# A change to a kernel

A Trainium2 kernel in raw Bass. Each change is traced through the code before it is run; then its result is given, and at the end why.

## The inputs

From the reference program:

~~~python
D_MODEL = 1024
BATCH = 1
SEQ = 1024
DEPTH = 1
DEC_BATCH = 1
DEC_SEQ = 2048
PAST_LEN = 128
N_META = 16
GRID_W = 64
Q_BLOCK = 128
ROPE_THETA = 10000.0
NORM_EPS = 1e-6
GQA_HEADS = 8
GQA_KV_HEADS = 2
GQA_HEAD_DIM = 64
GQA_WIDTH = GQA_HEADS * GQA_HEAD_DIM
MLA_HEADS = 8
MLA_Q_RANK = 256
MLA_KV_RANK = 128
MLA_NOPE_DIM = 64
MLA_ROPE_DIM = 32
MLA_V_DIM = 64
MLA_QK_DIM = MLA_NOPE_DIM + MLA_ROPE_DIM
MLA_WIDTH = MLA_HEADS * MLA_V_DIM
D_MIX = GQA_WIDTH + MLA_WIDTH
IN_SPLITS = (GQA_HEADS * GQA_HEAD_DIM,
             GQA_KV_HEADS * GQA_HEAD_DIM,
             GQA_KV_HEADS * GQA_HEAD_DIM,
             MLA_Q_RANK,
             MLA_KV_RANK,
             MLA_ROPE_DIM)
D_IN = 512 + 128 + 128 + 256 + 128 + 32
IN_SPLIT_POINTS = (512, 640, 768, 1024, 1152)
N_GROUPS = 4
EXPERTS_PER_GROUP = 8
N_EXPERTS = N_GROUPS * EXPERTS_PER_GROUP
TOP_K = 2
D_EXPERT = 256
MOE_BLOCK = 128
kernel_name = "hymba_gqa_mla_hier_moe_encoder"
~~~

The reference program's inputs, by name, type and shape:

~~~text
x_prompt: float32 [1, 1024, 1024]
x_sample: float32 [1, 2048, 1024]
meta_tokens: float32 [16, 1024]
norm_mix_g: float32 [1, 1024]
w_in: float32 [1, 1024, 1184]
gqa_q_norm_g: float32 [1, 64]
gqa_k_norm_g: float32 [1, 64]
mla_q_norm_g: float32 [1, 256]
mla_kv_norm_g: float32 [1, 128]
w_mla_q_up: float32 [1, 256, 768]
w_mla_kv_up: float32 [1, 128, 1024]
gqa_out_norm_g: float32 [1, 512]
mla_out_norm_g: float32 [1, 512]
w_out: float32 [1, 1024, 1024]
norm_ffn_g: float32 [1, 1024]
w_router_group: float32 [1, 1024, 4]
b_router_group: float32 [1, 4]
w_router_expert: float32 [1, 1024, 32]
b_router_expert: float32 [1, 32]
w_expert_gate: float32 [1, 32, 1024, 256]
w_expert_up: float32 [1, 32, 1024, 256]
w_expert_down: float32 [1, 32, 256, 1024]
norm_final_g: float32 [1024]
~~~

## The kernel

This version passes the check below. Parts that the changes do not touch are left out, as marked.

~~~python
import numpy as np
import concourse.bass as bass
from concourse import mybir
from contextlib import ExitStack
F32 = mybir.dt.float32
F32R = mybir.dt.float32r
I32 = mybir.dt.int32
U32 = mybir.dt.uint32
ALU = mybir.AluOpType
ACT = mybir.ActivationFunctionType
AX = mybir.AxisListType
P = 128
D = 1024
KC = D // P
SEQ, DEC_SEQ, META = 1024, 2048, 16
TOK = SEQ + DEC_SEQ
KEYS = TOK + META
TILES = TOK // P
SUP = 4
W = SUP * P
EPS = 1e-6
GH, GKV, GD = 8, 2, 64
MH, QR, KVR, ND, RD, VD = 8, 256, 128, 64, 32, 64
QKD = ND + RD
D_IN = 1184
ZG = 3
ZW = 396
D_PAD = ZG * ZW
ZQ, ZK, ZV, ZCQ, ZCKV, ZKR = 0, 512, 640, 768, 1024, 1152
GSCALE = GD ** -0.5
# ... lines 31 to 38 stand in the diff
BLOCKS_SURE = 2 * TOK // P
assert (2 * TOK + E * (P - 1)) // P < BLOCKS
def stage_project(nc, t):
    BT = 2
    BW = BT * P
    ROUNDS = TILES // (2 * BT)
    TR = 1056
    with ExitStack() as ctx:
        def sb(name, shape, dt=F32):
            return ctx.enter_context(nc.sbuf_tensor("a_" + name, shape, dt))
        def ps(name, shape):
            return ctx.enter_context(nc.psum_tensor("a_" + name, shape, F32))
        def sem(name):
            return ctx.enter_context(nc.semaphore("a_" + name))
        w_hi = sb("w_hi", [P, KC, D_PAD], F32R)
        w_lo = sb("w_lo", [P, KC, D_PAD], F32R)
# ... lines 55 to 57 left out
        ident = sb("ident", [P, P])
# ... lines 59 to 80 left out
        tA = sb("tA", [P, 4, GD])
# ... lines 82 to 89 stand in the diff
        vst_m = sb("vst_m", [P, BT, MH, VC])
        SIZES = [("qk_hi", 2 * 5 * BW), ("qk_lo", 2 * 5 * BW), ("mk_hi", 4 * BW), ("mk_lo", 4 * BW),
# ... lines 92 to 94 left out
        at = {}
# ... lines 96 to 100 left out
        mk_hi, mk_lo, qn_hi, qn_lo = [at[n].rearrange("p (a n) -> p a n", a=4) for n in ("mk_hi", "mk_lo", "qn_hi", "qn_lo")]
        qr_hi, qr_lo = [at[n].rearrange("p (a n) -> p a n", a=2) for n in ("qr_hi", "qr_lo")]
        trin = at["trin"].rearrange("p (s n) -> p s n", s=2)
        w_raw = stage[:, 0:KC * D_PAD].rearrange("p (c n) -> p c n", c=KC)
        psX = ps("psX", [P, 2, 512])
# ... lines 106 to 125 left out
        stored_m = sem("stored_m")
# ... lines 127 to 133 stand in the diff
            if B is None:
# ... lines 135 to 141 stand in the diff
            return [(1, 1), (0, 0), (0, 1), (1, 0)][k]
# ... lines 143 to 154 left out
        def _(sp):
# ... lines 156 to 159 left out
            def load_tab(T, s):
# ... lines 161 to 167 stand in the diff
                    p = slice(2 * kv * GD, 2 * kv * GD + 2 * GD)
                    out += [(t["KGH"][p, kc].rearrange("(d r) n -> r d n", d=2),
# ... lines 170 to 209 stand in the diff
                sp.wait_ge(tr_done, U + 1)
                sp.sem_inc(carrier, 1)
                sp.wait_ge(v_copied, U + 1)
                sp.sem_inc(carrier, 1)
# ... lines 214 to 280 left out
        def wait_stored_m(engine, B):
            if B is not None:
                engine.wait_ge(stored_m, 16 * META_M + 16 * STORES_M * B)
        @block.gpsimd
        def _(pool):
# ... lines 286 to 300 stand in the diff
                    T = 4 * g + 1 + k
# ... lines 302 to 309 left out
        def _(act):
# ... lines 311 to 345 left out
            def mla_out(B):
                units = FIRST if B is None else FULL
                wait_stored_m(act, B)
                for u, (kind, j) in enumerate(units):
# ... lines 350 to 354 left out
                    pair = slice(2 * j, 2 * j + 2)
                    if kind == "n":
                        nc.scalar.activation(qn_hi[:, pair, :].bitcast(F32R), two, ACT.Copy, scale=MSCALE).then_inc(mla_a, 1)
                    elif kind == "k" and B is None:
                        nc.scalar.activation(mk_hi[:, pair, P:P + META].bitcast(F32R), two[:, :, 0:META], ACT.Copy).then_inc(mla_a, 1)
                    elif kind == "k":
# ... lines 361 to 367 stand in the diff
            x_stats(0, 0)
# ... lines 369 to 398 left out
        def _(dve):
# ... lines 400 to 459 left out
            def mla_out(B):
# ... lines 461 to 465 left out
                for u, (kind, j) in enumerate(units):
# ... lines 467 to 469 left out
                    dve.wait_ge(mla_psum, past(B, "vknrs") + u + 1)
                    if kind in BY_ACT:
# ... lines 472 to 483 stand in the diff
                    elif kind == "n":
                        i = nc.vector.scalar_tensor_tensor(qn_lo[:, pair, :].bitcast(F32R), two, MSCALE, qn_hi[:, pair, :],
# ... lines 486 to 491 left out
            def mla_rope_out():
# ... lines 493 to 497 left out
                nc.vector.tensor_tensor(qr_lo[:, :, :].bitcast(F32R), qr_lo[:, :, :], qr_hi[:, :, :],
# ... lines 499 to 504 stand in the diff
            dve.wait_ge(setup, 16 * 6)
# ... lines 506 to 606 left out
def stage_attend(nc, t, mix, mix_loaded):
    with ExitStack() as ctx:
        def sb(name, shape, dt=F32):
            return ctx.enter_context(nc.sbuf_tensor("b_" + name, shape, dt))
        def ps(name, shape):
# ... lines 612 to 645 stand in the diff
        acc = ps("acc", [P, W])
        psO = ps("psO", [P, 2, W])
        psT = ps("psT", [P, 512])
# ... lines 649 to 651 left out
        ld_s = [sem("sample_loaded0"), sem("sample_loaded1")]
        ld_p = [sem("prompt_loaded0"), sem("prompt_loaded1")]
        s_psum = sem("s_psum")
# ... lines 655 to 660 stand in the diff
        ot_ready = sem("ot_ready")
# ... lines 662 to 665 left out
        m_psum = sem("m_psum")
        m_free = sem("m_free")
        nmx_ready = sem("nmx_ready")
        row_made = sem("row_made")
        row_loaded = sem("row_loaded")
        pool_carrier = sem("pool_carrier")
# ... lines 672 to 678 stand in the diff
                for c, (kc, kn, vc) in enumerate(ch):
                    ITEMS.append((qc, kc, kn, vc, c == 0, c == len(ch) - 1))
                BLOCKS_END.append((len(ITEMS) - 1, qc))
        NI = len(ITEMS)
        NB = len(BLOCKS_END)
# ... lines 684 to 694 stand in the diff
        UNIT_AT = {}
        calm = [j for j in range(R, R + SPAN) if j - 7 not in END_OF and ITEMS[j - DEN_LAG][2] != META]
# ... lines 697 to 721 stand in the diff
        def o_store(engine, h, b):
            engine.wait_ge(o_ready, h * NB + b + 3)
            if engine is not nc.scalar:
                engine.sem_inc(carrier, 1)
            qc = BLOCKS_END[b][1]
            engine.dma_start(t["O"].rearrange("(j p) c -> p j c", p=P)[:, qc // P:qc // P + SUP, bass.ds(h * VD, VD)],
                             ost[:, b % 2, :, :]).then_inc(o_stored[b % 2], 16)
        def over_heads(engine, head):
            def pair(i, lasts):
# ... lines 731 to 742 stand in the diff
                if part == "s":
                    q, k, sm = slice(SEQ, TOK), slice(SAMPLE, KT), ld_s[s]
                else:
                    q, k, sm = slice(0, SEQ), slice(0, SAMPLE), ld_p[s]
                def dma(dst, src):
                    sp.dma_start(dst.bitcast(F32), src).then_inc(sm, 16)
                if gqa:
# ... lines 750 to 756 left out
                    vh = i
                else:
# ... lines 759 to 764 left out
                    dma(k0[s][0:ND, k], t["KMH"][rk, k])
                    dma(k0[s][ND:QKD + 1, k], t["KRH"][:, k])
# ... lines 767 to 779 stand in the diff
                sp.dma_start(dst.bitcast(F32).rearrange("o (a b) -> o a b", b=P), nmxT[:, :].bitcast(F32)).then_inc(row_loaded, 16)
                sp.wait_ge(row_loaded, 16 * n + 16)
                sp.sem_inc(carrier, 1)
            sp.dma_start(ident[:, :], t["ident"]).then_inc(ident_loaded, 16)
            sp.wait_ge(cleared, 1)
            for s in range(2):
                load(s, 0, s, True, "s")
# ... lines 787 to 793 stand in the diff
                    return
                more = not isinstance(h, int) or h + 2 < HEADS
                kind = gqa if not isinstance(h, int) else h + 2 < GH
# ... lines 797 to 800 left out
                if more:
                    sp.wait_ge(pv_done, h * NI + NI + NP)
                    sp.sem_inc(carrier, 1)
                    load(h + 2, i + 1, s, kind, "p")
                o_store(sp, h, NB - 1)
            over_heads(sp, head)
# ... lines 807 to 840 stand in the diff
                for name in ("U2", "H2"):
                    act.dma_start(t[name][0:P, c * 256:c * 256 + 256], zeros[:, :]).then_inc(cleared_rows, 16)
# ... lines 843 to 848 stand in the diff
                        o_store(act, h, END_OF[j - 9])
                if not last:
# ... lines 851 to 857 left out
            for b in range(2):
                act.wait_ge(o_stored[b], 16 * (HEADS * NB // 2 + 1))
            act.wait_ge(cleared_rows, 2 * 16 * (D // 256))
# ... lines 861 to 880 stand in the diff
                dve.wait_ge(den_done, (h - GH) * NI + j + NP)
# ... lines 882 to 888 stand in the diff
# ... lines 889 to 892 left out
# ... lines 893 to 907 stand in the diff
                    dve.wait_ge(row_loaded, 16 * n)
                nc.vector.tensor_copy(nmxT[:, :], psT[0:TILES, 0:P])
# ... lines 910 to 931 left out
            nc.vector.tensor_tensor(pair_id[:, :], ident[:, 0:VD], ident[:, VD:2 * VD], ALU.add)
            nc.vector.memset(p_hi[:, :, :].bitcast(F32), 0.0)
# ... lines 934 to 944 stand in the diff
            finish(0)
            row(0, 0)
            dve.sem_inc(den_done, NP)
# ... lines 948 to 969 left out
        def _(pe):
            def qk(h, s, gqa, j):
                qc, kc, kn, _, _, _ = ITEMS[j]
# ... lines 973 to 980 left out
            def pv_hi(h, s, gqa, j):
                _, _, kn, vc, first, _ = ITEMS[j]
                b = BLOCK_OF[j]
# ... lines 984 to 992 stand in the diff
                else:
                    nc.tensor.matmul(psO[:, b % 2, :], v[s][:, vc, BOTH], p, start=first, stop=False)
            def pv_lo(h, s, gqa, j):
# ... lines 996 to 1004 stand in the diff
# ... lines 1005 to 1007 left out
                    i.then_inc(pv_done, 1)
                    return
# ... lines 1010 to 1023 stand in the diff
                nc.tensor.transpose(psT[0:TILES, 0:P], nmx[:, :], ident[:, :]).then_inc(t_psum, 1)
            def o_turn(h, b, u, gqa):
                pe.wait_ge(ot_ready, h * NB + b + 3)
                pe.wait_ge(t_free, u + 1)
                if not gqa:
                    pe.wait_ge(den_done, (h - GH) * NI + BLOCKS_END[b][0] + 1 + NP)
                for c in range(SUP):
                    cc = slice(c * P, c * P + P)
                    if gqa:
# ... lines 1033 to 1039 stand in the diff
            pe.sem_inc(o_ready, 2)
            pe.sem_inc(m_free, MB)
            pe.sem_inc(ot_ready, 2)
            pe.sem_inc(t_free, 1)
# ... lines 1044 to 1052 stand in the diff
                qk(0, 0, True, j)
# ... lines 1054 to 1056 left out
                    pv_lo(0, 0, True, j - LO_LAG)
# ... lines 1058 to 1064 stand in the diff
                i1 = i + s
                for j in range(R, NI):
                    qk(h, s, gqa, j)
# ... lines 1068 to 1073 stand in the diff
                    for u in units[1:]:
                        unit_of(h, i1, s, nxt, u)
# ... lines 1076 to 1080 left out
                for j in range(R):
# ... lines 1082 to 1089 left out
                    elif not last:
                        pv_lo(h + 1, 1 - s, nxt, j - LO_LAG)
# ... lines 1092 to 1098 stand in the diff
            return ctx.enter_context(nc.sbuf_tensor("c_" + name, shape, dt))
        def ps(name, shape):
            return ctx.enter_context(nc.psum_tensor("c_" + name, shape, F32))
        def sem(name):
# ... lines 1103 to 1111 stand in the diff
        b_r = sb("b_r", [NR, 1])
# ... lines 1113 to 1132 left out
        psY = ps("psY", [P, 2, 512])
# ... lines 1134 to 1140 stand in the diff
        x_loaded = [sem("x_loaded0"), sem("x_loaded1")]
        ostd_ready, orr_ready, os_ready = sem("ostd_ready"), sem("orr_ready"), sem("os_ready")
        oT_psum, oT_ready, hi_ready, lo_ready = sem("oT_psum"), sem("oT_ready"), sem("hi_ready"), sem("lo_ready")
# ... lines 1144 to 1164 left out
        def _(sp):
            def load_o(T, s):
                sp.dma_start(o[:, s, :], t["O"][bass.ds(T * P, P), :]).then_inc(o_loaded[s], 16)
            def load_x(T, s):
# ... lines 1169 to 1175 stand in the diff
            sp.dma_start(g_ffn[:, :], t["g_ffn"]).then_inc(small_loaded, 16)
# ... lines 1177 to 1197 left out
        def _(act):
# ... lines 1199 to 1217 left out
            def h_stats(T, s):
# ... lines 1219 to 1221 left out
                act.drain()
# ... lines 1223 to 1231 stand in the diff
            act.wait_ge(eps_ready, 1)
# ... lines 1233 to 1247 left out
        def _(dve):
# ... lines 1249 to 1281 left out
            def l_out(T):
                dve.wait_ge(l_psum, T + 1)
# ... lines 1284 to 1290 stand in the diff
            dve.drain()
            dve.wait_ge(mix_loaded, 16 * len(MIX_PARTS))
# ... lines 1293 to 1398 left out
        def sb(name, shape, dt=F32):
            return ctx.enter_context(nc.sbuf_tensor("r_" + name, shape, dt))
        def sem(name):
            return ctx.enter_context(nc.semaphore("r_" + name))
# ... lines 1403 to 1407 left out
        ones = sb("ones", [P, P])
        tok = sb("tok", [P, N])
        cols = sb("cols", [P, P])
# ... lines 1411 to 1432 left out
        both = sb("both", [P, N * E])
        total = sb("total", [P, N * E])
        before = sb("before", [P, N + 1, E])
# ... lines 1436 to 1439 left out
        base = sb("base", [P, N * E])
# ... lines 1441 to 1458 left out
        psT = ctx.enter_context(nc.psum_tensor("r_psT", [P, 2, 512], F32))
# ... lines 1460 to 1626 left out
        def sb(name, shape, dt=F32):
            return ctx.enter_context(nc.sbuf_tensor("e_" + name, shape, dt))
        def ps(name, shape):
            return ctx.enter_context(nc.psum_tensor("e_" + name, shape, F32))
        def sem(name):
            return ctx.enter_context(nc.semaphore("e_" + name))
        HC = DE // P
        HK = KC // 2
        ident = sb("ident", [P, P])
# ... lines 1636 to 1648 left out
        psX = ps("psX", [P, 2, 512])
# ... lines 1650 to 1665 left out
        carrier, pool_carrier = sem("carrier"), sem("pool_carrier")
# ... lines 1667 to 1871 left out
def stage_combine(nc, t):
    with ExitStack() as ctx:
        def sb(name, shape, dt=F32):
            return ctx.enter_context(nc.sbuf_tensor("f_" + name, shape, dt))
        def sem(name):
            return ctx.enter_context(nc.semaphore("f_" + name))
# ... lines 1878 to 1948 left out
def layouts(i):
# ... lines 1950 to 1952 left out
    rows = lambda a: np.broadcast_to(a, (P,) + a.shape)
    meta = np.zeros((P, D), f)
# ... lines 1955 to 1967 left out
        return np.repeat(co, 2, axis=1), np.stack([-si, si], axis=2).reshape(len(pr), rot)
# ... lines 1969 to 1972 left out
    cm, sm = angles(pr, pc, RD)
    rope_rows = np.concatenate([cg, sg, cm, sm], axis=1)
    rope_cols = np.stack([np.tile(a.T * f(MSCALE), (P // RD, 1))[:, P:] for a in (cm, sm)])
# ... lines 1976 to 1982 stand in the diff
        "w_vup": kv[:, :, ND:].reshape(KVR, MH * VD),
# ... lines 1984 to 1997 left out
SCRATCH = {
# ... lines 1999 to 2009 stand in the diff
# ... lines 2010 to 2019 left out
~~~

## The check

Each version is built for the chip and then run in the instruction-level simulator with its race detector on. The run must end, and the outputs must be finite and agree with the reference within bounds. A version can fail by a data race, a semaphore race, a deadlock, NaN or inf, wrong values, a read of memory that it has not written, or a refusal by the build. The simulator fills memory that was never written with NaN and refuses most reads of bytes that still belong to an earlier tile.

## Change 1, to the kernel above

~~~diff
--- before.py
+++ after.py
@@ -31,8 +31,7 @@
 MSCALE = QKD ** -0.5
 PAIRS = GH // 2
 NV = PAIRS + MH
-VC = 2 * VD
-KCOLS = KEYS + META
+VC = VD + 1
 G, EPG, E = 4, 8, 32
 DE = 256
 BLOCKS = 80
@@ -82,8 +81,8 @@
         qn = sb("qn", [P, 640])
         qs = sb("qs", [P, 640])
         kr_tmp = sb("kr_tmp", [P, 2 * RD])
-        kr = sb("kr", [P, 2, BW], F32R)
-        kr_hi, kr_lo = kr[0:RD + 1], kr[64:64 + RD]
+        kr_hi = sb("kr_hi", [RD + 1, 2, BW], F32R)
+        kr_lo = sb("kr_lo", [RD, 2, BW], F32R)
         cqT = sb("cqT", [P, 2, BW])
         ckvT = sb("ckvT", [P, BW])
         vst_g = sb("vst_g", [P, 2, BT, PAIRS, VC])
@@ -127,7 +126,7 @@
         carrier, pool_carrier = sem("carrier"), sem("pool_carrier")
         FULL = [("v", 0), ("v", 1), ("k", 0), ("k", 1), ("n", 0), ("n", 1), ("r", 0), ("s", 0)]
         FIRST = [("v", 1), ("k", 0), ("k", 1)]
-        BY_ACT, BY_DVE = "vkn", "vknrs"
+        BY_ACT, BY_DVE = "vkn", "knrs"
         def count(units, kinds):
             return sum(kind in kinds for kind, _ in units)
         def past(B, kinds):
@@ -135,7 +134,7 @@
                 return 0
             return count(FIRST, kinds) + B * count(FULL, kinds)
         STORES_T, STORES_M = 9, 7
-        META_T, META_M = 13, 5
+        META_T, META_M = 7, 3
         LAST = TILES
         block = ctx.enter_context(nc.Block())
         def place(k):
@@ -161,7 +160,11 @@
                 sp.dma_start(tab[:, s, :], t["rope_rows"][bass.ds(T * P, P), :]).then_inc(tab_loaded[s], 16)
             def load_cols(B):
                 sp.dma_start(colc[:, :, :], t["rope_cols"].rearrange("k p n -> p k n")[:, :, bass.ds(B * BW, BW)]).then_inc(col_loaded, 16)
-            def keys_t(b, c, n, kc):
+            def store_t(B, b):
+                meta = B is None
+                c = slice(P, P + META) if meta else slice(0, BW)
+                n = META if meta else BW
+                kc = bass.ds(0, META) if meta else bass.ds(B * BW + META, BW)
                 out = []
                 for kv in range(GKV):
                     r = slice(GD * kv, GD * kv + GD)
@@ -170,40 +173,35 @@
                              qk_hi[r, b, 4, c].unsqueeze(1).broadcast_to([GD, 2, n])),
                             (t["KGL"][2 * kv:2 * kv + 2, 0:GD, kc].rearrange("d r n -> r d n"),
                              qk_lo[r, b, 4, c].unsqueeze(1).broadcast_to([GD, 2, n]))]
-                return out + [(t["KRH"][:, kc], kr_hi[:, b, c].bitcast(F32)), (t["KRL"][:, kc], kr_lo[:, b, c].bitcast(F32))]
-            def keys_m(c, kc):
-                return [(t[name].rearrange("(j p) n -> p j n", p=P)[:, :, kc], tile[:, :, c])
-                        for name, tile in (("KMH", mk_hi), ("KML", mk_lo))]
-            def store_t(B, b):
+                out += [(t["KRH"][:, kc], kr_hi[:, b, c].bitcast(F32)), (t["KRL"][:, kc], kr_lo[:, b, c].bitcast(F32))]
                 g = slice(0, PAIRS * VC)
-                if B is None:
-                    c = slice(P, P + META)
-                    out = keys_t(b, c, META, bass.ds(0, META)) + keys_t(b, c, META, bass.ds(META + TOK, META))
-                    out += [(t["V"][bass.ds(0, META), g], vst_g[0:META, b, 1, :, :].rearrange("p h c -> p (h c)"))]
+                if meta:
+                    out += [(t["V"][kc, g], vst_g[0:META, b, 1, :, :].rearrange("p h c -> p (h c)"))]
                 else:
-                    kc, qc = bass.ds(B * BW + META, BW), bass.ds(B * BW, BW)
-                    out = keys_t(b, slice(0, BW), BW, kc)
+                    qc = bass.ds(B * BW, BW)
                     out += [(t["QGH"].rearrange("(j p) n -> p j n", p=P)[:, :, qc], qk_hi[:, b, 0:4, :]),
                             (t["QGL"].rearrange("(j p) n -> p j n", p=P)[:, :, qc], qk_lo[:, b, 0:4, :]),
                             (t["V"][kc, g].rearrange("(j p) c -> p j c", p=P),
                              vst_g[:, b, :, :, :].rearrange("p j h c -> p j (h c)"))]
-                assert len(out) == (META_T if B is None else STORES_T)
+                assert len(out) == (META_T if meta else STORES_T)
                 for o, i in out:
                     sp.dma_start(o, i).then_inc(stored_t[b], 16)
             def store_m(B):
+                meta = B is None
+                c = slice(P, P + META) if meta else slice(0, BW)
+                kc = bass.ds(0, META) if meta else bass.ds(B * BW + META, BW)
+                out = [(t[name].rearrange("(j p) n -> p j n", p=P)[:, :, kc], tile[:, :, c])
+                       for name, tile in (("KMH", mk_hi), ("KML", mk_lo))]
                 g = slice(PAIRS * VC, NV * VC)
-                if B is None:
-                    c = slice(P, P + META)
-                    out = keys_m(c, bass.ds(0, META)) + keys_m(c, bass.ds(META + TOK, META))
-                    out += [(t["V"][bass.ds(0, META), g], vst_m[0:META, 1, :, :].rearrange("p h c -> p (h c)"))]
+                if meta:
+                    out += [(t["V"][kc, g], vst_m[0:META, 1, :, :].rearrange("p h c -> p (h c)"))]
                 else:
-                    kc, qc = bass.ds(B * BW + META, BW), bass.ds(B * BW, BW)
-                    out = keys_m(slice(0, BW), kc)
+                    qc = bass.ds(B * BW, BW)
                     out += [(t[name].rearrange("(j p) n -> p j n", p=P)[:, :, qc], tile[:, :, :])
                             for name, tile in (("QNH", qn_hi), ("QNL", qn_lo), ("QRH", qr_hi), ("QRL", qr_lo))]
                     out += [(t["V"][kc, g].rearrange("(j p) c -> p j c", p=P),
                              vst_m[:, :, :, :].rearrange("p j h c -> p j (h c)"))]
-                assert len(out) == (META_M if B is None else STORES_M)
+                assert len(out) == (META_M if meta else STORES_M)
                 for o, i in out:
                     sp.dma_start(o, i).then_inc(stored_m, 16)
             def batch_t(U, B, b):
@@ -286,15 +284,13 @@
             def v_copy(T, s, b, j):
                 pool.wait_ge(z_ready, 3 * T + 2)
                 pool.sem_inc(pool_carrier, 1)
-                src = z[:, s, ZV:ZCQ].rearrange("p (h c) -> p h c", c=VD)
                 for copy in range(2):
-                    nc.gpsimd.tensor_copy(vst_g[:, b, j, copy:PAIRS:2, VD:VC].bitcast(F32R), src)
-                pool.drain()
-                for copy in range(2):
-                    i = nc.gpsimd.tensor_tensor(vst_g[:, b, j, copy:PAIRS:2, 0:VD].bitcast(F32R), src,
-                                                vst_g[:, b, j, copy:PAIRS:2, VD:VC], ALU.subtract)
+                    i = nc.gpsimd.tensor_copy(vst_g[:, b, j, copy:PAIRS:2, 0:VD],
+                                              z[:, s, ZV:ZCQ].rearrange("p (h c) -> p h c", c=VD))
                 i.then_inc(v_copied, 1)
             pool.sem_inc(stored_t[0], 16)
+            nc.gpsimd.memset(vst_g[:, :, :, :, :], 1.0)
+            pool.drain()
             v_copy(0, 0, 1, 1)
             def body(g, first, last):
                 for k in range(4):
@@ -361,7 +357,7 @@
                         nc.scalar.activation(mk_hi[:, pair, :].bitcast(F32R), two, ACT.Copy).then_inc(mla_a, 1)
                     else:
                         r = META if B is None else P
-                        nc.scalar.activation(vst_m[0:r, j, :, VD:VC].bitcast(F32R),
+                        nc.scalar.activation(vst_m[0:r, j, :, 0:VD],
                                              bank[0:r, :].rearrange("p (h c) -> p h c", c=VD), ACT.Copy).then_inc(mla_a, 1)
             act.wait_ge(consts, 1)
             xt_round(0, 0)
@@ -472,12 +468,7 @@
                         dve.wait_ge(mla_a, acts)
                     two = psX[:, u % 2, :].rearrange("p (a n) -> p a n", a=2)
                     pair = slice(2 * j, 2 * j + 2)
-                    if kind == "v":
-                        r = META if B is None else P
-                        i = nc.vector.tensor_tensor(vst_m[0:r, j, :, 0:VD].bitcast(F32R),
-                                                    psX[0:r, u % 2, :].rearrange("p (h c) -> p h c", c=VD),
-                                                    vst_m[0:r, j, :, VD:VC], ALU.subtract)
-                    elif kind == "k":
+                    if kind == "k":
                         c = slice(P, P + META) if B is None else slice(0, BW)
                         src = two[:, :, 0:META] if B is None else two
                         i = nc.vector.tensor_tensor(mk_lo[:, pair, c].bitcast(F32R), src, mk_hi[:, pair, c], ALU.subtract)
@@ -499,6 +490,7 @@
                                         ALU.subtract).then_inc(mla_rope, 1)
             nc.vector.memset(eps[:, :], EPS).then_inc(consts, 1)
             nc.vector.memset(kr_hi[RD:RD + 1, :, :].bitcast(F32), 1.0)
+            nc.vector.memset(vst_m[:, :, :, :], 1.0)
             dve.drain()
             xt_lo(0, 0)
             x_rstd(0, 0)
@@ -612,34 +604,34 @@
             return ctx.enter_context(nc.psum_tensor("b_" + name, shape, F32))
         def sem(name):
             return ctx.enter_context(nc.semaphore("b_" + name))
-        PROMPT, SAMPLE, META_S = META, META + SEQ, META + TOK
-        KT = KCOLS
+        PROMPT, SAMPLE = META, META + SEQ
+        KT = KEYS
         q0 = [sb(f"q0_{s}", [P, TOK], F32R) for s in range(2)]
         q1 = [sb(f"q1_{s}", [P, TOK], F32R) for s in range(2)]
         k0 = [sb(f"k0_{s}", [P, KT], F32R) for s in range(2)]
         k1 = [sb(f"k1_{s}", [P, KT], F32R) for s in range(2)]
-        v = [sb(f"v_{s}", [P, TILES, VC + 1], F32R) for s in range(2)]
-        v_meta = [sb(f"v_meta_{s}", [P, VC + 1], F32R) for s in range(2)]
-        REST, ROUNDED, BOTH = slice(0, VD), slice(VD, VC + 1), slice(0, VC)
+        v = [sb(f"v_{s}", [P, TILES, 2 * VD + 1], F32R) for s in range(2)]
+        v_raw = sb("v_raw", [P, TILES + 1, VD])
+        v_meta = [sb(f"v_meta_{s}", [P, 2 * VD + 1], F32R) for s in range(2)]
+        REST, HIGH, ROUNDED, BOTH = slice(0, VD), slice(VD, 2 * VD), slice(VD, 2 * VD + 1), slice(0, 2 * VD)
         M_HI, M_LO = slice(0, META), slice(32, 32 + META)
         ident = sb("ident", [P, P])
         pair_id = sb("pair_id", [P, VD])
         ones = sb("ones", [P, 1])
         zeros = sb("zeros", [P, 256])
-        NP = 6
+        NP = 5
         MB = 2
         prob = sb("prob", [P, NP, W])
         p_hi = sb("p_hi", [P, NP, W], F32R)
         p_lo = sb("p_lo", [P, NP, W], F32R)
         oT = sb("oT", [P, 2, W])
-        accS = sb("accS", [P, 2, W])
+        accS = sb("accS", [P, W])
         rden = sb("rden", [P, SUP])
         ost = sb("ost", [P, 2, SUP, VD])
-        CUT_S, CUT_P = [414, 414, 412, 412, 412], [348, 346, 346]
-        assert sum(CUT_S) == META + DEC_SEQ and sum(CUT_P) == META + SEQ
-        mx_s = sb("mx_s", [P, DEC_SEQ // P, len(CUT_S)])
-        mx_p = sb("mx_p", [P, SEQ // P, len(CUT_P)])
+        mx_s = sb("mx_s", [P, DEC_SEQ // P, 4])
+        mx_p = sb("mx_p", [P, SEQ // P, 2])
         nmx = sb("nmx", [P, TILES])
+        nmx_m = sb("nmx_m", [P, TILES])
         nmxT = sb("nmxT", [TILES, P], F32R)
         psS = ps("psS", [P, 2, W])
         psM = ps("psM", [P, MB, 512])
@@ -655,6 +647,7 @@
         p_ready = sem("p_ready")
         lo_ready = sem("lo_ready")
         lo_ready_dve = sem("lo_ready_dve")
+        v_rounded, v_ready = sem("v_rounded"), sem("v_ready")
         den_done = sem("den_done")
         meta_lo_ready = sem("meta_lo_ready")
         pv_done = sem("pv_done")
@@ -672,7 +665,7 @@
         carrier = sem("carrier")
         ITEMS = []
         BLOCKS_END = []
-        for base, n, k_at, meta_at in ((SEQ, DEC_SEQ, SAMPLE, META_S), (0, SEQ, PROMPT, 0)):
+        for base, n, k_at, meta_at in ((SEQ, DEC_SEQ, SAMPLE, 0), (0, SEQ, PROMPT, 0)):
             for qc in range(base, base + n, W):
                 ch = [(k_at + c * P, P, (base + c * P) // P) for c in range(n // P)]
                 ch.insert(1, (meta_at, META, TILES))
@@ -684,11 +677,10 @@
         END_OF = {j: b for b, (j, _) in enumerate(BLOCKS_END)}
         SAMPLE_LAST = BLOCKS_END[DEC_SEQ // W - 1][0]
         BLOCK_OF = [sum(e < j for e, _ in BLOCKS_END) for j in range(NI)]
-        UNITS = []
-        for first, tiles, at, cuts in ((SEQ // P, DEC_SEQ // P, SAMPLE, CUT_S), (0, SEQ // P, 0, CUT_P)):
-            for i in range(tiles):
-                UNITS += [(first + i, at + sum(cuts[:u]), cuts[u], u) for u in range(len(cuts))]
+        UNITS = [(SEQ // P + i, SAMPLE + u * 512, u) for i in range(DEC_SEQ // P) for u in range(4)]
+        UNITS += [(i, PROMPT + u * 512, u) for i in range(SEQ // P) for u in range(2)]
         NU = len(UNITS)
+        NM = NU + 1
         R = 6
         HI_LAG, LO_LAG, SPLIT_LAG, DEN_LAG = 2, 4, 2, 3
         SPAN = 70
@@ -697,25 +689,35 @@
         for u in range(NU):
             UNIT_AT.setdefault(calm[u * len(calm) // NU], []).append(u)
         FINISH_AT, ROW_AT = R + SPAN, R + SPAN + 3
+        POOL_EVERY = 8
+        V_AT = {16: slice(8, 16), 22: slice(16, 24), 40: slice(0, 8)}
         META_ITEM = [kn == META for _, _, kn, _, _, _ in ITEMS]
         NKEY = META_ITEM.count(False)
+        ON_POOL = [j for j in range(24, NI - 3) if j % POOL_EVERY == 0 and not META_ITEM[j]]
+        POOL_GQA, DVE_GQA = len(ON_POOL), NKEY - len(ON_POOL)
+        def on_pool(gqa, j):
+            return not gqa or j in ON_POOL
         def rest_of(h, j, gqa):
             n = META_ITEM[:j].count(False) + 1
-            return (lo_ready_dve, h * NKEY + n) if gqa else (lo_ready, (h - GH) * NKEY + n)
+            if not gqa:
+                return lo_ready, GH * POOL_GQA + (h - GH) * NKEY + n
+            before = sum(k < j for k in ON_POOL)
+            if j in ON_POOL:
+                return lo_ready, h * POOL_GQA + before + 1
+            return lo_ready_dve, h * DVE_GQA + n - before
         NUSE = NB + 1
         ROW_USE = sum(j + 6 < ROW_AT for j, _ in BLOCKS_END)
         assert all(j + 7 != ROW_AT for j, _ in BLOCKS_END)
         HEADS = GH + MH
         def loads_seen(i, gqa, part):
-            per_gqa, per_mla = (7, 9) if part == "s" else (9, 11)
+            per_gqa, per_mla = (7, 9) if part == "s" else (8, 10)
             if gqa:
                 return 16 * per_gqa * (i + 1)
             return 16 * per_mla * (i + 1) - 16 * (per_mla - per_gqa) * (GH // 2)
-        def slot_of(s, j):
-            return (s * NI + j) % NP
-        def reuse(s, j):
-            back = 2 * NI % NP
-            return back if s == 0 and j < back else NP
+        def slot_of(h, j):
+            return (h * NI + j) % NP
+        def bank_of(n, u):
+            return (n * NM + u) % MB
         def use(h, b, last):
             return h * NUSE + 1 + b + (1 if b >= ROW_USE and not last else 0)
         block = ctx.enter_context(nc.Block())
@@ -731,12 +733,11 @@
                 for s in range(2):
                     gqa, nxt, last = lasts[s]
                     head(2 * i + s, i, s, gqa, nxt, last)
-            with engine.Fori(0, GH // 2 - 1) as i:
-                pair(i, [(True, True, False)] * 2)
-            pair(GH // 2 - 1, [(True, True, False), (True, False, False)])
-            with engine.Fori(GH // 2, HEADS // 2 - 1) as i:
-                pair(i, [(False, False, False)] * 2)
-            pair(HEADS // 2 - 1, [(False, False, False), (False, None, True)])
+            for i in range(HEADS // 2):
+                lasts = []
+                for h in (2 * i, 2 * i + 1):
+                    lasts.append((h < GH, h + 1 < GH if h + 1 < HEADS else None, h + 1 == HEADS))
+                pair(i, lasts)
         @block.sync
         def _(sp):
             def load(h, i, s, gqa, part):
@@ -767,13 +768,17 @@
                     dma(k1[s][0:ND, k], t["KML"][rk, k])
                     dma(k1[s][ND:QKD, k], t["KRL"][:, k])
                     vh = m + PAIRS
-                vcol = bass.ds(vh * VC, VC)
+                vcol = bass.ds(vh * VC, VD)
+                if h > 0:
+                    sp.wait_ge(v_ready, 2 * h - (1 if part == "s" else 0))
+                    sp.sem_inc(carrier, 1)
                 if part == "s":
-                    dma(v[s][:, SEQ // P:TILES, BOTH], t["V"][META + SEQ:KEYS, vcol].rearrange("(c p) d -> p c d", p=P))
+                    sp.dma_start(v_raw[:, SEQ // P:TILES, :],
+                                 t["V"][META + SEQ:KEYS, vcol].rearrange("(c p) d -> p c d", p=P)).then_inc(sm, 16)
                 else:
-                    dma(v[s][:, 0:SEQ // P, BOTH], t["V"][META:META + SEQ, vcol].rearrange("(c p) d -> p c d", p=P))
-                    for rows in (M_HI, M_LO):
-                        dma(v_meta[s][rows, BOTH], t["V"][0:META, vcol])
+                    sp.dma_start(v_raw[:, 0:SEQ // P, :],
+                                 t["V"][META:META + SEQ, vcol].rearrange("(c p) d -> p c d", p=P)).then_inc(sm, 16)
+                    sp.dma_start(v_raw[0:META, TILES, :], t["V"][0:META, vcol]).then_inc(sm, 16)
             def row(n, s, gqa):
                 sp.wait_ge(row_made, n + 1)
                 dst = q1[s][GD:GD + 1, :] if gqa else q0[s][QKD:QKD + 1, :]
@@ -787,7 +792,9 @@
                 load(s, 0, s, True, "p")
             row(0, 0, True)
             for name in MIX_PARTS:
-                src = t["w_out"].rearrange("(p c) n -> p c n", c=KC)[:, 0:KC // 2, :] if name == "w_out" else t[name]
+                src = t[name]
+                if name == "w_out":
+                    src = src.rearrange("(p c) n -> p c n", c=KC)
                 sp.dma_start(mix[name], src).then_inc(mix_loaded, 16)
             def head(h, i, s, gqa, nxt, last):
                 if last:
@@ -807,34 +814,67 @@
         @block.gpsimd
         def _(pool):
             def remainder(h, s, gqa, j):
-                if gqa or META_ITEM[j]:
+                if META_ITEM[j] or not on_pool(gqa, j):
                     return
-                slot = slot_of(s, j)
+                slot = slot_of(h, j)
                 pool.wait_ge(p_ready, h * NI + j + 3)
                 nc.gpsimd.tensor_tensor(p_lo[:, slot, :], prob[:, slot, :], p_hi[:, slot, :].bitcast(F32),
                                         ALU.subtract).then_inc(lo_ready, 1)
+            def v_rest(n, c):
+                s = n % 2
+                if c.start == SEQ // P:
+                    pool.wait_ge(v_rounded, 3 * n + 1)
+                elif c.start > 0:
+                    pool.wait_ge(v_rounded, 3 * n + 2)
+                else:
+                    pool.wait_ge(v_rounded, 3 * n + 3)
+                m = nc.gpsimd.tensor_tensor(v[s][:, c, REST], v_raw[:, c, :], v[s][:, c, HIGH].bitcast(F32), ALU.subtract)
+                if c.start == 0:
+                    for rows in (M_HI, M_LO):
+                        pool.drain()
+                        m = nc.gpsimd.tensor_tensor(v_meta[s][rows, REST], v_raw[M_HI, TILES, :],
+                                                    v_meta[s][M_HI, HIGH].bitcast(F32), ALU.subtract)
+                    pool.drain()
+                if c.stop == TILES or c.start == 0:
+                    m.then_inc(v_ready, 1)
             pool.wait_ge(cleared, 1)
+            for c in V_AT.values():
+                v_rest(0, c)
             def head(h, i, s, gqa, nxt, last):
                 for j in range(NI):
                     remainder(h, s, gqa, j)
+                    if not last and j in V_AT:
+                        v_rest(h + 1, V_AT[j])
             over_heads(pool, head)
         @block.scalar
         def _(act):
             def exp(h, s, gqa, j):
                 _, _, kn, _, _, _ = ITEMS[j]
                 act.wait_ge(s_psum, h * NI + j + 1)
-                act.wait_ge(pv_done, h * NI + j + 1 + NP - reuse(s, j))
+                act.wait_ge(pv_done, h * NI + j + 1)
                 if not gqa:
-                    act.wait_ge(den_done, (h - GH) * NI + j + 1 + NP - reuse(s, j))
-                slot = slot_of(s, j)
+                    act.wait_ge(den_done, (h - GH) * NI + j + 1)
+                slot = slot_of(h, j)
                 nc.scalar.activation(p_hi[0:kn, slot, :], psS[0:kn, j % 2, :], ACT.Exp)
                 nc.scalar.activation(prob[0:kn, slot, :], psS[0:kn, j % 2, :], ACT.Exp).then_inc(p_ready, 1)
             def o_out(h, b, gqa):
                 r = VD + 1 if gqa else P
                 act.wait_ge(pv_done, h * NI + BLOCKS_END[b][0] + 1 + NP)
                 nc.scalar.activation(oT[0:r, b % 2, :], psO[0:r, b % 2, :], ACT.Copy).then_inc(ot_ready, 1)
+            def v_round(n, i, gqa, c):
+                s = n % 2
+                if c.start == SEQ // P:
+                    act.wait_ge(ld_s[s], loads_seen(i, gqa, "s"))
+                if c.start == 0:
+                    act.wait_ge(ld_p[s], loads_seen(i, gqa, "p"))
+                    for rows in (M_HI, M_LO):
+                        nc.scalar.activation(v_meta[s][rows, HIGH], v_raw[M_HI, TILES, :], ACT.Copy)
+                    act.drain()
+                nc.scalar.activation(v[s][:, c, HIGH], v_raw[:, c, :], ACT.Copy).then_inc(v_rounded, 1)
             act.sem_inc(pv_done, NP)
             act.wait_ge(cleared, 1)
+            for c in V_AT.values():
+                v_round(0, 0, True, c)
             for j in range(R):
                 exp(0, 0, True, j)
             for c in range(D // 256):
@@ -843,6 +883,8 @@
             def head(h, i, s, gqa, nxt, last):
                 for j in range(R, NI):
                     exp(h, s, gqa, j)
+                    if not last and j + 3 in V_AT:
+                        v_round(h + 1, i + s, nxt, V_AT[j + 3])
                     if j - 5 in END_OF:
                         o_out(h, END_OF[j - 5], gqa)
                     if j - 9 in END_OF:
@@ -861,20 +903,22 @@
         @block.vector
         def _(dve):
             def meta_rest(h, s, j):
-                slot = slot_of(s, j)
+                slot = slot_of(h, j)
                 nc.vector.tensor_tensor(p_hi[M_LO, slot, :], prob[M_HI, slot, :], p_hi[M_HI, slot, :].bitcast(F32),
                                         ALU.subtract).then_inc(meta_lo_ready, 1)
             def split(h, s, j):
+                if on_pool(True, j) and not META_ITEM[j]:
+                    return
                 dve.wait_ge(p_ready, h * NI + j + 3)
                 if META_ITEM[j]:
                     meta_rest(h, s, j)
                     return
-                slot = slot_of(s, j)
+                slot = slot_of(h, j)
                 nc.vector.tensor_tensor(p_lo[:, slot, :], prob[:, slot, :], p_hi[:, slot, :].bitcast(F32),
                                         ALU.subtract).then_inc(lo_ready_dve, 1)
             def den_add(h, s, j):
                 _, _, kn, _, first, last = ITEMS[j]
-                slot = slot_of(s, j)
+                slot = slot_of(h, j)
                 dve.wait_ge(p_ready, h * NI + j + 3)
                 if META_ITEM[j]:
                     meta_rest(h, s, j)
@@ -882,7 +926,7 @@
                 if first:
                     m = nc.vector.tensor_copy(acc[:, :], prob[:, slot, :])
                 else:
-                    out = accS[:, BLOCK_OF[j] % 2, :] if last else acc[0:kn, :]
+                    out = accS[:, :] if last else acc[0:kn, :]
                     m = nc.vector.tensor_tensor(out, acc[0:kn, :], prob[0:kn, slot, :], ALU.add)
                 m.then_inc(den_done, 1)
             def follow(h, s, gqa, j):
@@ -893,15 +937,19 @@
             def lag(gqa):
                 return SPLIT_LAG if gqa else DEN_LAG
             def unit(n, u):
-                q, _, n_keys, g = UNITS[u]
-                dve.wait_ge(m_psum, n * NU + u + 1)
+                q, _, g = UNITS[u]
+                dve.wait_ge(m_psum, n * NM + u + 1)
                 dst = mx_s[:, q - SEQ // P, g:g + 1] if q >= SEQ // P else mx_p[:, q, g:g + 1]
-                nc.vector.tensor_reduce(dst, psM[:, u % MB, 0:n_keys], AX.X, ALU.max).then_inc(m_free, 1)
+                nc.vector.tensor_reduce(dst, psM[:, bank_of(n, u), :], AX.X, ALU.max).then_inc(m_free, 1)
             def finish(n):
+                dve.wait_ge(m_psum, n * NM + NM)
+                nc.vector.tensor_reduce(nmx_m[:, :], psM[:, bank_of(n, NU), 0:TILES * META].rearrange("p (a b) -> p a b", b=META),
+                                        AX.X, ALU.max, negate=True).then_inc(m_free, 1)
                 dve.drain()
                 nc.vector.tensor_reduce(nmx[:, SEQ // P:], mx_s[:, :, :], AX.X, ALU.max, negate=True)
                 nc.vector.tensor_reduce(nmx[:, 0:SEQ // P], mx_p[:, :, :], AX.X, ALU.max, negate=True)
-                dve.drain().then_inc(nmx_ready, 1)
+                dve.drain()
+                nc.vector.tensor_tensor(nmx[:, :], nmx[:, :], nmx_m[:, :], ALU.min).then_inc(nmx_ready, 1)
             def row(n, u):
                 dve.wait_ge(t_psum, u + 1)
                 if not isinstance(n, int) or n > 0:
@@ -934,11 +982,11 @@
             nc.vector.memset(p_lo[:, :, :].bitcast(F32), 0.0)
             for s in range(2):
                 nc.vector.memset(v_meta[s][:, BOTH].bitcast(F32), 0.0)
-                nc.vector.memset(v_meta[s][:, VC:VC + 1].bitcast(F32), 0.0)
+                nc.vector.memset(v_meta[s][:, 2 * VD:2 * VD + 1].bitcast(F32), 0.0)
                 dve.drain()
                 for rows in (M_HI, M_LO):
-                    nc.vector.memset(v_meta[s][rows, VC:VC + 1].bitcast(F32), 1.0)
-                nc.vector.memset(v[s][:, :, VC:VC + 1].bitcast(F32), 1.0)
+                    nc.vector.memset(v_meta[s][rows, 2 * VD:2 * VD + 1].bitcast(F32), 1.0)
+                nc.vector.memset(v[s][:, :, 2 * VD:2 * VD + 1].bitcast(F32), 1.0)
             dve.drain().then_inc(cleared, 1)
             for u in range(NU):
                 unit(0, u)
@@ -984,9 +1032,11 @@
                 if kn == META:
                     return
                 pe.wait_ge(p_ready, h * NI + j + 3)
+                if j == 0:
+                    pe.wait_ge(v_ready, 2 * h + 1)
                 if first:
                     pe.wait_ge(ot_ready, h * NB + b + 1)
-                p = p_hi[:, slot_of(s, j), :]
+                p = p_hi[:, slot_of(h, j), :]
                 if gqa:
                     nc.tensor.matmul(psO[0:VD + 1, b % 2, :], v[s][:, vc, ROUNDED], p, start=first, stop=False)
                     nc.tensor.matmul(psO[0:VD, b % 2, :], v[s][:, vc, REST], p, start=False, stop=False)
@@ -996,9 +1046,11 @@
                 _, _, kn, vc, _, last = ITEMS[j]
                 b = BLOCK_OF[j]
                 if kn == META:
+                    if b == 0:
+                        pe.wait_ge(v_ready, 2 * h + 2)
                     pe.wait_ge(p_ready, h * NI + j + 3)
                     pe.wait_ge(meta_lo_ready, h * NB + b + 1)
-                    slot = slot_of(s, j)
+                    slot = slot_of(h, j)
                     if gqa:
                         nc.tensor.matmul(psO[0:VD, b % 2, :], v_meta[s][M_HI, REST], p_hi[M_HI, slot, :], start=False, stop=False)
                         i = nc.tensor.matmul(psO[0:VD + 1, b % 2, :], v_meta[s][0:48, ROUNDED], p_hi[0:48, slot, :],
@@ -1010,14 +1062,21 @@
                 ready, n = rest_of(h, j, gqa)
                 pe.wait_ge(ready, n)
                 r, cols = (VD + 1, ROUNDED) if gqa else (P, BOTH)
-                nc.tensor.matmul(psO[0:r, b % 2, :], v[s][:, vc, cols], p_lo[:, slot_of(s, j), :],
+                nc.tensor.matmul(psO[0:r, b % 2, :], v[s][:, vc, cols], p_lo[:, slot_of(h, j), :],
                                  start=False, stop=last).then_inc(pv_done, 1)
             def unit(n, s, gqa, u):
-                q, kc, kn, _ = UNITS[u]
-                pe.wait_ge(m_free, n * NU + u + 1)
+                q, kc, _ = UNITS[u]
+                pe.wait_ge(m_free, n * NM + u + 1)
                 r = P if gqa else QKD
-                nc.tensor.matmul(psM[:, u % MB, 0:kn], q0[s][0:r, q * P:q * P + P], k0[s][0:r, kc:kc + kn],
+                nc.tensor.matmul(psM[:, bank_of(n, u), :], q0[s][0:r, q * P:q * P + P], k0[s][0:r, kc:kc + 512],
                                  start=True, stop=True).then_inc(m_psum, 1)
+            def meta(n, s, gqa):
+                pe.wait_ge(m_free, n * NM + NM)
+                r = P if gqa else QKD
+                for q in range(TILES):
+                    m = nc.tensor.matmul(psM[:, bank_of(n, NU), q * META:q * META + META], q0[s][0:r, q * P:q * P + P],
+                                         k0[s][0:r, 0:META], start=True, stop=True)
+                m.then_inc(m_psum, 1)
             def row(n, u):
                 pe.wait_ge(nmx_ready, n + 1)
                 pe.wait_ge(t_free, u + 1)
@@ -1033,7 +1092,7 @@
                         m = nc.tensor.transpose(psT[:, c * (VD + 1):(c + 1) * (VD + 1)], oT[0:VD + 1, b % 2, cc], ident[0:VD + 1, 0:VD + 1])
                     else:
                         nc.tensor.matmul(psT[:, c * VD:c * VD + VD], oT[:, b % 2, cc], pair_id[:, :], start=True, stop=True)
-                        m = nc.tensor.matmul(psT[:, SUP * VD + c:SUP * VD + c + 1], accS[:, b % 2, cc], ones[:, :],
+                        m = nc.tensor.matmul(psT[:, SUP * VD + c:SUP * VD + c + 1], accS[:, cc], ones[:, :],
                                              start=True, stop=True)
                 m.then_inc(t_psum, 1)
             pe.sem_inc(p_ready, 2)
@@ -1044,9 +1103,10 @@
             pe.wait_ge(ident_loaded, 16)
             pe.wait_ge(ld_s[0], loads_seen(0, True, "s"))
             for u in range(NU):
-                if UNITS[u][0] == 0 and UNITS[u][3] == 0:
+                if UNITS[u][0] == 0 and UNITS[u][2] == 0:
                     pe.wait_ge(ld_p[0], loads_seen(0, True, "p"))
                 unit(0, 0, True, u)
+            meta(0, 0, True)
             row(0, 0)
             pe.wait_ge(row_loaded, 16)
             for j in range(R):
@@ -1058,7 +1118,7 @@
             def unit_of(h, i1, s, nxt, u):
                 if u == 0:
                     pe.wait_ge(ld_s[1 - s], loads_seen(i1, nxt, "s"))
-                if UNITS[u][0] == 0 and UNITS[u][3] == 0:
+                if UNITS[u][0] == 0 and UNITS[u][2] == 0:
                     pe.wait_ge(ld_p[1 - s], loads_seen(i1, nxt, "p"))
                 unit(h + 1, 1 - s, nxt, u)
             def head(h, i, s, gqa, nxt, last):
@@ -1068,6 +1128,8 @@
                     units = () if last else UNIT_AT.get(j, ())
                     for u in units[:1]:
                         unit_of(h, i1, s, nxt, u)
+                    if not last and j == FINISH_AT:
+                        meta(h + 1, 1 - s, nxt)
                     if not last and j == ROW_AT:
                         row(h + 1, h * NUSE + 1 + ROW_USE)
                     pv_hi(h, s, gqa, j - HI_LAG)
@@ -1092,7 +1154,7 @@
                 o_turn(h, NB - 1, use(h, NB - 1, last), gqa)
             over_heads(pe, head)
 MIX_PARTS = ("w_out", "g_out", "ident")
-MIX_SHAPES = ([P, KC // 2, D], [P, KC], [P, P])
+MIX_SHAPES = ([P, KC, D], [P, KC], [P, P])
 def stage_mix_out(nc, t, logits, mix, mix_loaded):
     with ExitStack() as ctx:
         def sb(name, shape, dt=F32):
@@ -1103,9 +1165,7 @@
             return ctx.enter_context(nc.semaphore("c_" + name))
         NR = G + E
         H = D // 2
-        w_first, g_out, ident = [mix[name] for name in MIX_PARTS]
-        w_second = sb("w_second", [P, KC // 2, D])
-        w_raw = [(w_first, w_second)[c // (KC // 2)][:, c % (KC // 2), :] for c in range(KC)]
+        w_raw, g_out, ident = [mix[name] for name in MIX_PARTS]
         w_hi = sb("w_hi", [P, KC, D], F32R)
         w_lo = sb("w_lo", [P, KC, D], F32R)
         w_r = sb("w_r", [P, KC, NR])
@@ -1134,7 +1194,7 @@
         psU = ps("psU", [P, 2, 512])
         psR = ps("psR", [NR, 512])
         psL = ps("psL", [P, 512])
-        small_loaded, second_loaded = sem("small_loaded"), sem("second_loaded")
+        small_loaded = sem("small_loaded")
         w_hi_ready, w_lo_ready = sem("w_hi_ready"), sem("w_lo_ready")
         eps_ready = sem("eps_ready")
         o_loaded = [sem("o_loaded0"), sem("o_loaded1")]
@@ -1169,7 +1229,6 @@
                 sp.dma_start(x[:, s, :], t["xall"][bass.ds(T * P + P, P), :]).then_inc(x_loaded[s], 16)
             load_o(0, 0)
             load_o(1, 1)
-            sp.dma_start(w_second[:, :, :], t["w_out"].rearrange("(p c) n -> p c n", c=KC)[:, KC // 2:KC, :]).then_inc(second_loaded, 16)
             load_x(0, 0)
             sp.dma_start(w_r[:, :, :], t["w_r"].rearrange("(p c) n -> p c n", c=KC)).then_inc(small_loaded, 16)
             sp.dma_start(b_r[:, :], t["b_r"]).then_inc(small_loaded, 16)
@@ -1223,9 +1282,7 @@
                 nc.scalar.activation(hstd[:, s:s + 1], hss[:, s:s + 1], ACT.Sqrt, scale=1.0 / D,
                                      bias=eps[:, 0:1]).then_inc(hstd_ready, 1)
             def w_round(c):
-                if c == KC // 2:
-                    act.wait_ge(second_loaded, 16)
-                nc.scalar.activation(w_hi[:, c, :], w_raw[c], ACT.Copy).then_inc(w_hi_ready, 1)
+                nc.scalar.activation(w_hi[:, c, :], w_raw[:, c, :], ACT.Copy).then_inc(w_hi_ready, 1)
             act.wait_ge(mix_loaded, 16 * len(MIX_PARTS))
             for c in range(2):
                 w_round(c)
@@ -1284,7 +1341,7 @@
                 nc.vector.tensor_copy(logits[:, bass.ds(T * NR, NR)], psL[:, 0:NR]).then_inc(l_ready, 1)
             def w_rest(c):
                 dve.wait_ge(w_hi_ready, c + 1)
-                nc.vector.tensor_tensor(w_lo[:, c, :], w_raw[c], w_hi[:, c, :].bitcast(F32),
+                nc.vector.tensor_tensor(w_lo[:, c, :], w_raw[:, c, :], w_hi[:, c, :].bitcast(F32),
                                         ALU.subtract).then_inc(w_lo_ready, 1)
             nc.vector.memset(lg[:, :], 0.0)
             nc.vector.memset(eps[:, :], EPS).then_inc(eps_ready, 1)
@@ -1976,7 +2033,7 @@
     inv_n = np.broadcast_to(np.array([1 / GD] * 10 + [1 / QR, 1 / KVR], f), (P, 12))
     a = {
         "xall": xall, "xallT": xall.reshape(TILES + 1, P, P, KC).transpose(0, 2, 3, 1).reshape(-1, D),
-        "ones": np.ones((PAIRS, KCOLS), f), "rope_rows": rope_rows, "rope_cols": rope_cols, "ident": np.eye(P, dtype=f),
+        "ones": np.ones((PAIRS, KEYS), f), "rope_rows": rope_rows, "rope_cols": rope_cols, "ident": np.eye(P, dtype=f),
         "g_mix": i["norm_mix_g"][0].reshape(P, KC), "g_cq": i["mla_q_norm_g"][0].reshape(2, P).T,
         "g_ckv": i["mla_kv_norm_g"][0].reshape(P, 1), "g_rows": g_rows, "inv_n": inv_n,
         "w_in": np.concatenate([i["w_in"][0], np.zeros((D, D_PAD - D_IN), f)], axis=1), "w_qup": qup, "w_kup": kv[:, :, :ND].reshape(KVR, MH * ND),
@@ -1999,11 +2056,11 @@
     "QGH": ([GH * GD, TOK], F32), "QGL": ([GH * GD, TOK], F32),
     "QNH": ([MH * ND, TOK], F32), "QNL": ([MH * ND, TOK], F32),
     "QRH": ([MH * RD, TOK], F32), "QRL": ([MH * RD, TOK], F32),
-    "KGH": ([PAIRS * GD, KCOLS], F32), "KGL": ([PAIRS, GD + 1, KCOLS], F32),
-    "KMH": ([MH * ND, KCOLS], F32), "KML": ([MH * ND, KCOLS], F32),
-    "KRH": ([RD + 1, KCOLS], F32), "KRL": ([RD, KCOLS], F32),
+    "KGH": ([PAIRS * GD, KEYS], F32), "KGL": ([PAIRS, GD + 1, KEYS], F32),
+    "KMH": ([MH * ND, KEYS], F32), "KML": ([MH * ND, KEYS], F32),
+    "KRH": ([RD + 1, KEYS], F32), "KRL": ([RD, KEYS], F32),
     "V": ([KEYS, NV * VC], F32),
-    "MX": ([TOK], F32), "O": ([TOK, D], F32),
+    "O": ([TOK, D], F32),
     "H2": ([P + TOK, D], F32), "U2": ([P + TOK, D], F32),
 }
 def kernel(**inputs):
~~~

### Trace

1. Hunks in order.
- `VC` becomes 65, `KCOLS` goes; `kr_hi`/`kr_lo` become separate tensors; `BY_DVE` drops "v"; `META_T, META_M` become 7, 3; meta keys are stored once.
- `v_copy` is a plain copy; `vst_g`, `vst_m` get a memset of 1.0; ACT writes `vst_m[..., 0:VD]`; the DVE "v" branch goes.
- Attend: new `v_raw`, `nmx_m`, semaphores `v_rounded`, `v_ready`; `NP` = 5; `accS` has one buffer; units are 512 wide, `NM = NU + 1`; `slot_of(h, j)`, `bank_of`; `over_heads` is unrolled.
- `load` fills `v_raw` behind a `v_ready` wait; `w_out` is loaded whole.
- Pool gains `v_rest` and some GQA remainders; ACT gains `v_round`; DVE `finish` reduces the meta bank; PE gains `meta` and `v_ready` waits.
- Mix-out drops `w_second`; scratch shapes use `KEYS`.

2. Project stage. Meta stores: 2 per kv × 2 + KRH, KRL + V = 7; `store_m` gives 2 + 1 = 3; full batches give 9 and 7. All match the asserts. The `vst_g` memset is followed by `pool.drain()`, the `vst_m` memset by `dve.drain()`. With DVE's "v" instruction removed, PE and the store have to rely on `mla_a` for that unit; those waits lie in lines left out.

3. Sizes. NI = 4×17 + 2×9 = 86, NB = 6, block ends 16, 33, 50, 67, 76, 85. NU = 64 + 16 = 80, NM = 81. Meta items are j = 1, 18, 35, 52, 69, 78. `ON_POOL` = 24, 32, …, 80 (8 items), DVE_GQA = 72. `rest_of(0, 24)` gives `lo_ready` 1; `rest_of(0, 25)`: n = 24, before = 1, `lo_ready_dve` 23, and DVE has split items 0–25 less 1, 18, 24, which is 23. The counts agree.

4. Initial loads and the single `v_raw`. Does head 1's load overwrite head 0's values? Order on SP: `load(0,"s")`, `load(0,"p")`, `load(1,"s")` waits `v_ready` ≥ 1, `load(1,"p")` waits ≥ 2. Pool's prologue runs c = 8:16, 16:24, 0:8, incrementing after 16:24 (value 1) and after 0:8 (value 2). Each `v_rest` follows `v_rounded` 1, 2, 3, which ACT gives after `ld_s[0]` ≥ 112 and `ld_p[0]` ≥ 128. Neither depends on `row(0, 0, True)`, so no cycle forms. The "p" count is 6 + 2 = 8 DMAs, consistent with the old 6 + 3 = 9.

5. Steady state. In head h, ACT rounds head h+1 at j = 13, 19, 37; Pool subtracts at 16, 22, 40. `load(h+2,"s")` waits `v_ready` ≥ 2h+3, raised at Pool's j = 22 of head h; "p" waits 2h+4, raised at j = 40. Is `v[1-s]` overwritten while head h−1's PV still reads it? Before `v_round` at j = 13, `exp(h, 13)` waited `pv_done` ≥ h·NI + 14; less the initial NP = 5, all items of head h−1 are done. That wait closes it. PE waits 2h+1 at j = 0 and 2h+2 at the first meta item, before any prompt tile is read.

6. Slots and banks. `slot_of` runs over a global index mod 5; `exp` waits for item j−5's `pv_lo`, issued at PE step j−1 (LO_LAG 4), so the wait can be met. `bank_of`: for n = 0, unit 79 uses bank 1, meta (index 80) bank 0, head 1's unit 0 (index 81) bank 1. `m_free` starts at 2; `meta` waits n·81 + 81, so index n·81 + 78 has been read. The 24 meta matmuls fill 384 columns of one bank with no accumulation. `finish` drains before the `min`.

7. `v_rest` operands. `for rows in (M_HI, M_LO)` writes `v_meta[s][32:48, REST]` from two inputs at partition 0. Both inputs share a start partition; 32 is a quadrant start. Drains separate the Pool instructions. ACT's copy from partitions 0:16 into 32:48 is followed by `act.drain()`. The Trainium skill does not say whether GpSimd or ScalarE may shift output partitions this way; a refusal stays possible. The increment `m.then_inc(v_ready, 1)` is attached to the last subtraction, which follows a drain.

8. `accS` with one buffer. Writer: `den_add` with `last`, `out = accS[:, :]`. Reader: PE's `o_turn`, `nc.tensor.matmul(psT[...], accS[:, cc], ones[:, :])`, after `den_done` covers the block end. The read-after-write is ordered. Is the next write ordered after that read? Take h = 8, b = 0. The read happens at about PE step 22. The next write is `den_add(8, 33)`, which waits `p_ready` ≥ h·NI + 36, that is `exp(33)` done given the initial 2. `exp(33)` waited `s_psum` for `qk(33)`, issued after the step-22 matmuls. The Trainium skill's "PSUM — Partial Sum Buffer" page states that matmuls start and complete in program order, so the read is finished. Closed.

9. The short blocks and the head boundary. Block 4 ends at 76, is read at step 82, and block 5's write is `den_add(85)`, needing `qk(85)`, later than step 82. Block 5 is read by the `o_turn(h, NB - 1, ...)` at the end of `head`, after the next head's first R items; the next write is item 16 of head h+1, whose `qk` is issued later. Both are ordered, with a margin of three steps in the first case; the exact placing of `o_turn` in the loop is left out, inferred from `j + 6 < ROW_AT`.

10. Semaphore waits. `v_rounded` has ACT as sole producer, `v_ready` and `lo_ready` only Pool. Could `ld_p[s]` or `ld_s[s]` be passed by a later load's increments? A later load on slot s waits for `pv_done` past PE's use before its first DMA, and its `v_raw` DMAs also wait for `v_ready` values that follow ACT's wait. SP's new waits are each followed by `sp.sem_inc(carrier, 1)`. ACT passes i + s for head h+1: h = 1 gives i1 = 1, head 2 on slot 0, 16×7×2 = 224, two loads. Correct.

11. Space per partition in attend. q0, q1: 4×12288 = 49152; k: 4×12352 = 49408; `v`: 2×24×129×4 = 24768; `v_raw` 6400; `v_meta` 1032; prob trio 3×5×2048 = 30720; `oT` 4096; `accS` 2048; `ost` 2048; ident, pair_id, zeros 1792; maxima about 1150; mix 32768 + 544. Sum about 205,950 bytes. Against the passing version: +16384 (w_out) +6400 −6144 −2048 −256 = about +14.3 KiB. The "SBUF — State Buffer" page of the Trainium skill gives about 208 KiB (212,992) usable. The margin is about 7,000 bytes before tensors living outside the stage, such as `logits` (24×36×4 = 3456), whose allocation is left out. It fits on the visible lines.

12. Values. `REST` = raw − rounded, `HIGH` = rounded; the layout matches the old `[REST | ROUNDED]` and column 128 keeps its 1.0. The maximum includes meta keys through `min` of negated maxima. `w_raw[:, c, :]` is read after `mix_loaded`.

13. Forecast. No certain fault appears in the printed lines. The remaining risks are a build refusal (space, partition shift on Pool) and unseen project-stage waits. The riskiest new access is the single `accS`, closed by `dve.wait_ge(p_ready, h * NI + j + 3)` through `qk` order. A pass is expected.

Verdict before the run: it passes the check (chance of passing: 62 in 100).

### Result

The version passed the check. It also gave the right result on a Trainium2 chip.

## Why change 1 passed

A near version failed with a data race:

~~~text
RaceCondition: Serialization hazard (Pool instruction with Q7 core 2 writing SBUF partitions 32-47 then Pool instruction with Q7 core 0 writing SBUF partitions 32-47): the earlier instruction is Pool instruction #59 and engine Pool is only synchronized with Pool instructions through #55 when the current instruction issues; two Q7 cores both reading, or both writing, the same 16 SBUF partitions at the same time can corrupt data and hang the Pool engine (seen on trn2 hardware). Make the Pool engine wait for the earlier instruction's completion before it issues the current one.
Earlier instruction:
[cut]
~~~

From that version to this one:

~~~diff
--- before.py
+++ after.py
@@ -832,4 +832,5 @@
                 if c.start == 0:
                     for rows in (M_HI, M_LO):
+                        pool.drain()
                         m = nc.gpsimd.tensor_tensor(v_meta[s][rows, REST], v_raw[M_HI, TILES, :],
                                                     v_meta[s][M_HI, HIGH].bitcast(F32), ALU.subtract)
~~~

The weakest place is the new `v_rest` on the Pool engine when `c.start == 0`. It first runs `nc.gpsimd.tensor_tensor(v[s][:, c, REST], ...)` over all 128 partitions, then twice a 16-partition subtraction into `v_meta[s][rows, REST]`; for `M_LO` the inputs sit in partitions 0–15 and the output in 32–47.

The Trainium skill's "GPSIMD Engine Reference" states that consecutive Pool instructions are no barrier between the cores. Core 2 writes partitions 32–47 in the wide instruction. The message names core 0 as the later writer of those partitions, which fits the `M_LO` subtraction. The earlier instruction is cut; it is likely the wide subtraction.

The deciding rule comes from the message: two cores may not both read, or both write, the same 16 partitions unsynchronised, even in different tensors.

The line `pool.drain()` at the head of `for rows in (M_HI, M_LO):` closes it. The "PSUM — Partial Sum Buffer" page says a drain waits for the engine to go fully idle. The `pool.drain()` after the loop likewise separates the `M_LO` write from the next full-width Pool instruction. The near version lacks the in-loop drain and failed the check with this race; no chip run of it is shown.

The trace in hindsight. Step 7 held the deciding line, "Drains separate the Pool instructions", but did not say what they prevent; step 13 ranked `accS` riskiest instead.

Step 2's "2 per kv × 2 + KRH, KRL + V = 7" recounts to 4 + 2 + 1 = 7 and stands, as do NI = 86, NM = 81, DVE_GQA = 72. Step 11 is false in one number: +16384 +6400 −6144 −2048 −256 is 14,336 bytes, which is 14.0 KiB and not "about +14.3 KiB"; its margin comes from the full sum and does not change.

The build and the chip run settle the open doubts: the partition-shifted writes on Pool and ScalarE are accepted, and the space fits. Step 2 rested on left-out project-stage waits, steps 8 and 9 on a guessed place for `o_turn`, step 11 on unseen allocations.

To carry over. When a change adds a GpSimd instruction whose output partitions differ from its input partitions, work out which Q7 core touches each 16-partition group in it and in its Pool neighbours. Check that a drain or semaphore wait stands on both sides, even where the tensors differ.
